# A change to a kernel

A Trainium2 kernel in raw Bass for eight cores. Each change is traced through the code before it is run; then its result is given, and at the end why.

## The inputs

From the reference program:

~~~python
D_MODEL = 1024
BATCH = 8
SEQ = 4096
DEPTH = 2
D_MIX = D_MODEL
D_A = D_MIX // 2
D_B = D_MIX - D_A
CHUNK = 128
H_A = 4
HD_A = D_A // H_A
H_B = 4
HD_B = D_B // H_B
CONV_W = 31
D_FF = 4 * D_MODEL
IN_COLS = 2 * D_A + 2 * D_B
EPS = 1e-6
def setup_inputs(seed: int = 0) -> dict:
    key = jax.random.key(seed)
    ks = jax.random.split(key, 20)
    f32 = jnp.float32
    nrm = lambda k, shape, scale: jax.random.normal(k, shape, f32) * scale
    return {
        "x": jax.random.normal(ks[0], (BATCH, SEQ, D_MODEL), f32),
        "norm1_g": 1.0 + nrm(ks[1], (DEPTH, D_MODEL), 0.05),
        "w_in": nrm(ks[2], (DEPTH, D_MODEL, IN_COLS), D_MODEL ** -0.5),
        "sgu_ln_g": 1.0 + nrm(ks[3], (DEPTH, D_A), 0.05),
        "sgu_ln_b": nrm(ks[4], (DEPTH, D_A), 0.02),
        "sgu_w": nrm(ks[5], (DEPTH, H_A, CHUNK, CHUNK), CHUNK ** -0.5),
        "sgu_b": 1.0 + nrm(ks[6], (DEPTH, H_A, CHUNK), 0.1),
        "conv_w": nrm(ks[7], (DEPTH, CONV_W, D_B), CONV_W ** -0.5),
        "conv_b": nrm(ks[8], (DEPTH, D_B), 0.02),
        "conv_ln_g": 1.0 + nrm(ks[9], (DEPTH, D_B), 0.05),
        "conv_ln_b": nrm(ks[10], (DEPTH, D_B), 0.02),
        "w_out": nrm(ks[11], (DEPTH, D_MIX, D_MODEL), D_MIX ** -0.5),
        "norm2_g": 1.0 + nrm(ks[12], (DEPTH, D_MODEL), 0.05),
        "w_ff1": nrm(ks[13], (DEPTH, D_MODEL, D_FF), D_MODEL ** -0.5),
        "w_ff2": nrm(ks[14], (DEPTH, D_FF, D_MODEL), D_FF ** -0.5),
        "final_g": 1.0 + nrm(ks[15], (D_MODEL,), 0.05),
    }
~~~

## The kernel

This version passes the check below. Parts that the changes do not touch are left out, as marked.

~~~python
import numpy as np
from contextlib import ExitStack
import concourse.bass as bass
import concourse.mybir as mybir
from concourse.bass_utils import run_bass_kernel_spmd
F32 = mybir.dt.float32
BF16 = mybir.dt.bfloat16
AF = mybir.ActivationFunctionType
ALU = mybir.AluOpType
AX = mybir.AxisListType
D = 1024
T = 4096
TB = 1024
NB = T // TB
DFF = 4096
EPS = 1e-6
NSLOT = 8
KW = 31
PH = 4
NM = TB // PH
NQ = (KW - 1 + PH - 1) // PH + 1
HALO = NQ - 1
NS = NQ * PH
O_G1, O_G2, O_GF, O_SLG, O_SLB, O_CB, O_CG, O_CBE = 0, 16, 32, 40, 48, 56, 88, 120
NPV = 152
T_WS, T_BIAS, T_TAP = 0, 1024, 2048
NPT = 2048 + 32 * NS
LI = 2
SLOTS = 8
FILLS = [("wi", 2), ("wi", 3), ("wi", 1), ("wi", 0)] + [("tap", g) for g in range(4)] + [("wo", 0), ("wo", 1)]
SEVEN = FILLS[:]
# ... lines 32 to 35 left out
KEPT_NO = {f: k for k, f in enumerate(FILLS)}
V_BANK = (0, 1, 3, 1, 0, 1, 4, 5)
MEAN_BANK = (2, 0, 3, 3)
VAR_BANK = (2, 6)
U_BANK = ((2, 3), (3, 7), (7, 6), (0, 1))
SGU_BANK = ((1, 5), (4, 2), (5, 3), (2, 5))
OUT_BANK = (4, 0, 7, 6, 2, 1, 3)
def seven(i, q):
    return i >= LI and q > 0
def fills_of(i):
    return SEVEN if i >= LI else FILLS
ALL_FILLS = [(i, f) for i in range(LI * NB) for f in fills_of(i)]
PLACE = {key: n for n, key in enumerate(ALL_FILLS)}
def slot_of(i, *fill):
    return PLACE[(i, fill)] % SLOTS
# ... lines 51 to 61 left out
def fill_before(i, *fill):
    n = PLACE[(i, fill)] - SLOTS
    return ALL_FILLS[n] if n >= 0 else None
def slot_before(i, *fill):
    prior = fill_before(i, *fill)
    return done_with(*prior) if prior else None
def following(na, nb):
    out = [[] for _ in range(na)]
    ia = ib = 0
    while ia < na or ib < nb:
        if ib >= nb or (ia < na and ia * nb <= ib * na):
            ia += 1
        else:
            out[ia - 1].append(ib)
            ib += 1
    return out
class Counts:
    def __init__(self, nc, stack, known):
        self.nc, self.stack, self.known = nc, stack, known
        self.handle, self.value, self.now = {}, {}, {}
    def sem(self, kind):
        if kind not in self.handle:
            self.handle[kind] = self.stack.enter_context(self.nc.semaphore("s_" + kind))
        return self.handle[kind]
    def tick(self, kind, *key, by=1):
        self.value[kind] = self.value.get(kind, 0) + by
        self.now[(kind,) + key] = self.value[kind]
        return self.sem(kind), by
    def dma(self, kind, *key):
        return self.tick(kind, *key, by=16)
class Waits:
    def __init__(self, engine, counts):
        self.engine, self.counts, self.seen = engine, counts, {}
    def wait_ge(self, kind, *key):
        v = self.counts.known.get((kind,) + key)
        if v is None:
            assert not self.counts.known, (kind,) + key
            return
        if self.seen.get(kind, 0) < v:
            self.engine.wait_ge(self.counts.sem(kind), v)
            self.seen[kind] = v
def build_once(known):
    nc = bass.Bass("TRN2", target_bir_lowering=False)
    xT = nc.dram_tensor("xT", [D, T], F32, kind="ExternalInput").ap()
    w_in = nc.dram_tensor("w_in", [2 * D, 2048], F32, kind="ExternalInput").ap()
    w_out = nc.dram_tensor("w_out", [2 * D, D], F32, kind="ExternalInput").ap()
    w_ff1 = nc.dram_tensor("w_ff1", [2 * D, DFF], F32, kind="ExternalInput").ap()
    w_ff2 = nc.dram_tensor("w_ff2", [2 * DFF, D], F32, kind="ExternalInput").ap()
    pv_d = nc.dram_tensor("pv", [128, NPV], F32, kind="ExternalInput").ap()
    pt_d = nc.dram_tensor("pt", [128, NPT], F32, kind="ExternalInput").ap()
    outT = nc.dram_tensor("outT", [D, T], F32, kind="ExternalOutput").ap()
    tapd = nc.dram_tensor("tapd", [8, 128, 4096], BF16, kind="Internal").ap()
    spd = nc.dram_tensor("spd", [4, PH, 128, NM], BF16, kind="Internal").ap()
    gad = nc.dram_tensor("gad", [4, PH, 128, NM], BF16, kind="Internal").ap()
    wbd = nc.dram_tensor("wbd", [LI, len(FILLS), 128, 4096], BF16, kind="Internal").ap()
    ssd = nc.dram_tensor("ssd", [LI, 4, 2, 128, 4096], BF16, kind="Internal").ap()
    st = ExitStack()
    C = Counts(nc, st, known)
    def sb(name, shape, dt):
        return st.enter_context(nc.sbuf_tensor(name, shape, dt))
    X = sb("X", [128, 8, TB], F32)
    H = sb("H", [128, 8, TB], BF16)
    MIX = sb("MIX", [128, 8, TB], BF16)
    U = sb("U", [128, 4, TB], BF16)
    VN = sb("VN", [128, 8, 512], BF16)
    Fb = sb("F", [128, 2, 8, 512], BF16)
    GP = sb("GP", [128, 4, PH, HALO + NM], BF16)
    TAIL = sb("TAIL", [128, 2, 4, PH, HALO], BF16)
    SIG = sb("SIG", [128, 2, 512], F32)
    RT = sb("RT", [128, 2, 512], F32)
    SQ = sb("SQ", [128, 2, 1024], BF16)
    CS = sb("CS", [128, 2, NM], BF16)
    NSD = sb("NSD", [128, 2, 512], F32)
    W = sb("W", [128, SLOTS, 8, 512], BF16)
    TP8 = sb("TP8", [128, 32, 128], BF16)
    NSF = sb("NSF", [128, 512], F32)
    PV = sb("PV", [128, NPV], F32)
    TAPS = sb("TAPS", [128, 32, NS], BF16)
    MASK = sb("MASK", [128, 32], BF16)
    WM = sb("WM", [128, 8, 128], BF16)
    ADD = sb("ADD", [128, 8, 128], F32)
    ONESB = sb("ONESB", [128, 128], BF16)
    SEL = sb("SEL", [128, 128], BF16)
    ONESJ = sb("ONESJ", [128, 128], BF16)
    NEGJ = sb("NEGJ", [128, 128], BF16)
    CBS = sb("CBS", [128, 8], F32)
    CBC = sb("CBC", [128, 32], F32)
    ST = sb("ST", [128, 8, 6], F32)
    MV = sb("MV", [128, 8, 2], F32)
    SDV = sb("SDV", [128, 8], F32)
    RV = sb("RV", [128, 8], F32)
    EPSC = sb("EPSC", [128, 1], F32)
    WARM = sb("WARM", [128, 1], F32)
    PSA = st.enter_context(nc.psum_tensor("ps", [128, 4096], F32))
    def bank(b, n=1):
        return PSA[:, b * 512:(b + n) * 512]
# ... lines 158 to 162 left out
    PT = F_f32[:, 0:NPT]
    NJF = F_f32[:, NPT:NPT + 128]
    def gv(tc):
        return F_f32[:, tc * 512:(tc + 1) * 512]
    def cc_buf(gi):
        return (MIX_f32[:, 0:1024], MIX_f32[:, 1024:2048], SIGf, NSDf)[gi]
    def tsl(tt):
        return slice(tt * 512, (tt + 1) * 512)
    def chunks(ap):
        return ap.rearrange("p (c j m) -> p c j m", c=4, j=PH)
    def phases(ap):
        return ap.rearrange("p j (c m) -> p c j m", c=4)
    def mixv(kc, tt):
        return MIX[:, kc, :].rearrange("p (j m) -> p j m", j=PH)[:, :, tt * 128:(tt + 1) * 128]
    def pvc(off, i):
        return PV[:, off + i: off + i + 1]
    def xs(dc, tt):
        return X[:, dc, tsl(tt)]
    def ms(dc, tt):
        return MIX_f32[:, dc * 512:(dc + 1) * 512]
    def sqbuf(name, dc):
        return X2[:, dc, :] if name == "u" else VN[:, dc, :]
    def sqfirst(name):
        flat = (U if name == "u" else VN)[:].rearrange("p a b -> p (a b)")
        return flat[:, 0:1024].bitcast(F32)
    SQ_F32 = SQ[:].rearrange("p a b -> p (a b)").bitcast(F32)
    def sqpart(name, dc):
        return sqfirst(name) if dc == 0 else SQ_F32[:, (dc % 2) * 512:(dc % 2) * 512 + 512]
    def half(slot, k):
        return W[:, slot, 4 * k:4 * k + 4, :].rearrange("p a b -> p (a b)")
    VNf = VN[:].rearrange("p a b -> p (a b)")
    GPf = GP[:].rearrange("p a b c -> p (a b c)")
    def product(name):
        return (VNf[:, 0:2048], VNf[:, 2048:4096], GPf[:, 0:2048], GPf[:, 2048:4096])[name - 1]
    Uf32 = U[:].rearrange("p a b -> p (a b)").bitcast(F32)
    def part(name, j, q=0):
        if name == "rc" and q == 3:
            return Uf32[:, (j % 2) * 512:(j % 2) * 512 + 512]
        return {"p1": SQ_F32[:, (j % 2) * 512:(j % 2) * 512 + 512], "u2": SIG[:, j % 2, :], "u3": RT[:, j % 2, :],
                "rc": NSD[:, j % 2, :]}[name]
    def f_event(i, q, tt, hc):
        return ("fa" if seven(i, q) and (tt or hc >= 4) else "f", i, q, tt, hc)
    def added(i, n, tt):
        return tt == 1 if n == "n2" else n == "nf" or i % LI > 0
    NADD = 4
    def tapflat(slot):
        return W[:, slot, :, :].rearrange("p a b -> p (a b)")
    def mean_ap(gi):
        return RT[:, gi // 2, (gi % 2) * NM:(gi % 2 + 1) * NM]
    relu_slots = [SIG[:, 0, :], SIG[:, 1, :], RT[:, 0, :], RT[:, 1, :]]
    NL = LI * NB
    def place(i):
        return i // LI, i % LI
    def is_last(i):
        return i % LI == LI - 1
    def has_more(i):
        return is_last(i) and i + 1 < NL
    def carry_of(i):
        if i == 0:
            return []
        if i % LI:
            return [("ss1", 1), ("h1", 8)]
        return [("fs", 1), ("fx", 10), ("xr", 8)]
    def expand(parts):
        return [(n, k) for n, c in parts for k in range(c)]
    def tensor_program():
        pe, on = nc.tensor, Waits(nc.tensor, C)
        emptied = {}
        turn = {"banks": [0, 1, 2, 3, 4, 5], "k": 0}
        def set_banks(banks):
            turn["banks"], turn["k"] = banks, 0
        def next_bank():
            b = turn["banks"][turn["k"] % len(turn["banks"])]
            turn["k"] += 1
            return b
        def claim(b, *by):
            if b in emptied:
                on.wait_ge(*emptied[b])
            emptied[b] = by
        def weights_in(i, *fill):
            if i == 0 and fill[0] == "wi" and fill[1] >= 2:
                return
            if fill[0] == "tap":
                if i >= LI:
                    on.wait_ge("tapld%d" % fill[1], i)
                return
            on.wait_ge("w%d" % slot_of(i, *fill), i, fill)
        def norm_sum(i, n, tt, buf):
            b = 6 + tt
            claim(b, "ln", i, n, tt)
            first = NADD if added(i, n, tt) else 0
            for dc in range(first, 8):
                if dc == first and first:
                    on.wait_ge("sqadd", i, n, tt, NADD)
                else:
                    on.wait_ge("sq", i, n, tt, dc)
                mm = pe.matmul(bank(b), lhsT=ONESB[:], rhs=sqbuf(buf, dc), start=(dc == first), stop=(dc == 7))
            mm.then_inc(*C.tick("ss", i, n, tt))
# ... lines 261 to 292 left out
        def v_mm(i, tc):
            s = slot_of(i, "wi", 1)
            weights_in(i, "wi", 1)
            b = V_BANK[tc]
            claim(b, "gv", i, tc)
            for dc in range(8):
                on.wait_ge("h", i, "n1", tc // 4, dc)
                mm = pe.matmul(bank(b), lhsT=H[:, dc, tc * 128:(tc + 1) * 128], rhs=W[:, s, dc, :],
                               start=(dc == 0), stop=(dc == 7))
            mm.then_inc(*C.tick("v", i, tc))
        def u_mm(i, cc, tt):
            s = slot_of(i, "wi", 0)
            weights_in(i, "wi", 0)
            b = U_BANK[cc][tt]
            claim(b, "ug", i, cc, tt)
            for dc in range(8):
                mm = pe.matmul(bank(b), lhsT=W[:, s, dc, cc * 128:(cc + 1) * 128], rhs=H[:, dc, tsl(tt)],
                               start=(dc == 0), stop=(dc == 7))
            mm.then_inc(*C.tick("u", i, cc, tt))
# ... lines 312 to 331 left out
        def conv_mean(i, gi):
            b = MEAN_BANK[gi]
            claim(b, "cmean", i, gi)
            on.wait_ge("csum", i, gi)
            pe.matmul(bank(b)[:, 0:NM], lhsT=NEGJ[:], rhs=CS[:, gi % 2, :], start=True,
                      stop=True).then_inc(*C.tick("mean", i, gi))
        def conv_var(i, pair):
            b = VAR_BANK[pair]
            claim(b, "cln", i, pair)
            for k in range(2):
                on.wait_ge("csq", i, 2 * pair + k)
                for a in range(PH):
                    mm = pe.matmul(bank(b)[:, k * NM:(k + 1) * NM], lhsT=ONESJ[:],
                                   rhs=SQ[:, k, a * NM:(a + 1) * NM], start=(a == 0), stop=(a == PH - 1))
            mm.then_inc(*C.tick("var", i, pair))
# ... lines 347 to 369 left out
        def wout_whole(i, tt, dco):
            b = next_bank()
            claim(b, "xo", i, tt, dco)
            wout_mm(i, tt, dco, b, range(8))
        def ff1_mm(i, q, tt, hc):
            s = slot_of(i, "w1", q, hc // 4)
            weights_in(i, "w1", q, hc // 4)
            b = next_bank()
            claim(b, "f", i, q, tt, hc)
            ff1_bank[(i, q, tt, hc)] = b
            for dc in range(8):
                on.wait_ge("h", i, "n2", tt, dc)
                mm = pe.matmul(bank(b), lhsT=W[:, s, dc, (hc % 4) * 128:(hc % 4 + 1) * 128], rhs=H[:, dc, tsl(tt)],
                               start=(dc == 0), stop=(dc == 7))
            mm.then_inc(*C.tick("ff1", i, q, tt, hc))
# ... lines 385 to 388 left out
            def of(slot, k, j):
                return [W[:, slot, 4 * k + kc, j * 128:(j + 1) * 128] for kc in range(4)]
            def tile(k, tt):
                return [H[:, 4 * k + kc, tsl(tt)] for kc in range(4)]
            def summed(name):
                return [product(name)[:, kc * 512:(kc + 1) * 512] for kc in range(4)]
            def multiply(kind, j, b, lhs, rhs, start):
                for kc in range(4):
                    mm = pe.matmul(bank(b), lhsT=lhs[kc], rhs=rhs[kc], start=start and kc == 0,
                                   stop=kc == 3, skip_group_check=True)
                mm.then_inc(*C.tick("product", kind, i, q, j))
            def p1(j):
                claim(banks[3 * (j % 2)], "f", i, q, 0, j)
                multiply("p1", j, banks[3 * (j % 2)], of(w[0], 0, j), tile(0, 0), True)
            def p6(j):
                claim(banks[3 * (j % 2) + 1], "combined", "c21", i, q, j)
                multiply("p6", j, banks[3 * (j % 2) + 1], of(w[2], 1, j), summed(2), True)
            def p5(j):
                claim(banks[3 * (j % 2) + 2], "combined", "c12", i, q, j)
                multiply("p5", j, banks[3 * (j % 2) + 2], of(w[2], 0, j), summed(1), True)
            def p2(j):
                on.wait_ge("p1c", i, q, j)
                multiply("p2", j, banks[3 * (j % 2)], of(w[0], 1, j), tile(1, 0), False)
            def p7(j):
                on.wait_ge("combined", "u2", i, q, j)
                multiply("p7", j, banks[3 * (j % 2) + 1], of(w[3], 0, j), summed(3), False)
            def p4(j):
                on.wait_ge("combined", "u3", i, q, j)
                multiply("p4", j, banks[3 * (j % 2) + 1], of(w[1], 1, j), summed(4), False)
            def p3(j):
                on.wait_ge("combined", "c22", i, q, j)
                multiply("p3", j, banks[3 * (j % 2) + 2], of(w[3], 1, j), tile(1, 1), False)
# ... lines 421 to 458 left out
        def ff2_mm(i, q, tt, dco):
            b = next_bank()
            claim(b, "xf", i, q, tt, dco)
            ff2_part(i, q, tt, dco, b, (0, 1, 2, 4, 5, 6, 3, 7) if seven(i, q) else range(8), True, True)
        on.wait_ge("sel")
        claim(0, "jones")
        pe.matmul(bank(0)[:, 0:128], lhsT=SEL[:], rhs=SEL[:], start=True, stop=True).then_inc(*C.tick("selmm"))
        on.wait_ge("ones")
        norm_sum(0, "n1", 0, "u")
        for i in range(NL):
# ... lines 469 to 476 left out
            for gi in range(4 if i else 0):
                gated(i, 0, gi)
                for k in fol[gi]:
                    if carry[k][0] == "ss1":
                        norm_sum(i, "n1", 1, "u")
                    if carry[k][0] == "fs":
                        norm_sum(i - 1, "nf", 1, "v")
            for gi in range(4):
                gated(i, 1, gi)
            if i == 0:
                on.wait_ge("cbs")
                on.wait_ge("njf")
                claim(2, "cbc")
                pe.matmul(bank(2)[:, 0:8], lhsT=NJF, rhs=CBS[:], start=True, stop=True).then_inc(*C.tick("cbm"))
                on.wait_ge("wm")
                for hf in range(2):
                    claim(6 + hf, "add")
                    pe.matmul(bank(6 + hf), lhsT=ONESB[:], rhs=WM[:, hf * 4:hf * 4 + 4, :].rearrange("p a t -> p (a t)"),
                              start=True, stop=True).then_inc(*C.tick("wsum", hf))
            if i < LI:
                on.wait_ge("jones")
# ... lines 498 to 533 left out
            for dco in range(8):
                wout_whole(i, 1, dco)
                if dco == 0:
                    norm_sum(i, "n2", 0, "v")
            for q in range(3):
                if seven(i, q):
                    seven_quarter(i, q)
                for hc in range(0 if seven(i, q) else 8):
                    ff1_mm(i, q, 0, hc)
                    if q == 0 and hc == 1:
                        norm_sum(i, "n2", 1, "u")
                for hc in range(0 if seven(i, q) else 8):
                    ff1_mm(i, q, 1, hc)
                pre = expand([("sq", 8), ("ss", 1)]) if more and q == 2 else []
                fol = following(16, len(pre))
                for k in range(16):
                    if not seven(i, q) or k >= 3:
                        ff2_mm(i, q, k // 8, k % 8)
                    for j in fol[k]:
                        if pre[j][0] == "ss":
                            norm_sum(i + 1, "n1", 0, "u")
            if seven(i, 3):
                seven_quarter(i, 3)
                for dco in range(3, 8):
                    ff2_mm(i, 3, 0, dco)
                for dco in range(8):
                    ff2_mm(i, 3, 1, dco)
                    if dco == 1:
                        if last:
                            norm_sum(i, "nf", 0, "v")
                        else:
                            norm_sum(i + 1, "n1", 0, "u")
                if more:
                    norm_sum(i + 1, "n1", 1, "u")
            else:
                for hc in range(8):
                    ff1_mm(i, 3, 0, hc)
                for dco in range(8):
                    ff2_mm(i, 3, 0, dco)
                side = side_of(i)
                fol = following(8, len(side))
                for hc in range(8):
                    ff1_mm(i, 3, 1, hc)
                    for j in fol[hc]:
                        if side[j][0] == "fs":
                            norm_sum(i, "nf", 0, "v")
                        elif side[j][0] == "ss0":
                            norm_sum(i + 1, "n1", 0, "u")
                        elif side[j][0] == "ss1":
                            norm_sum(i + 1, "n1", 1, "u")
                for dco in range(8):
                    ff2_mm(i, 3, 1, dco)
        norm_sum(NL - 1, "nf", 1, "v")
    def side_of(i):
        if not is_last(i):
            return expand([("none", 1), ("ss0", 1), ("h0", 8)])
        return expand([("none", 1), ("fs", 1), ("fx", 10)] + ([("sq1", 8), ("ss1", 1)] if has_more(i) else []))
    def scalar_program():
        act, on = nc.scalar, Waits(nc.scalar, C)
        prev = {"norm": None, "seven": None}
        def square(i, n, tt, dc, src, buf):
            if src is ms:
                on.wait_ge("xm%d" % dc, i, tt)
            elif i == 0 and n == "n1":
                on.wait_ge("x%d%d" % (tt, dc), 0)
            elif n == "n2":
                on.wait_ge("xo", i, tt, dc)
            else:
                on.wait_ge("xf", i if n == "nf" else i - 1, 3, tt, dc)
            if dc == 0:
                if i == 0 and n == "n1":
                    pass
                elif buf == "v":
                    if n == "n2":
                        on.wait_ge("sgu", i, 3, 1)
                    else:
                        on.wait_ge("ss", i, "n2" if tt == 0 else "nf", 0)
                        if seven(i, 3) and n != "n2":
                            on.wait_ge("product", "p3", i, 3, 3)
                        elif i < LI and n != "n2":
                            on.wait_ge("st0", i, 3)
                else:
                    if n == "n2":
                        on.wait_ge("sgu2", i, 3, 1)
                    else:
                        on.wait_ge("ss", *((i - 1, "n2", 1) if tt == 0 else (i, "n1", 0)))
            if added(i, n, tt) and dc <= NADD:
                if dc in (1, 2):
                    if prev["norm"]:
                        on.wait_ge("sqadd", *prev["norm"], dc + 2)
                    if prev["seven"]:
                        on.wait_ge("fa", *prev["seven"], 0, 7)
                elif dc >= 3:
                    on.wait_ge("sqadd", i, n, tt, dc - 2)
                if dc == NADD:
                    prev["norm"] = (i, n, tt)
                out = sqpart(buf, dc)
            else:
                out = sqbuf(buf, dc)
            if dc == 0 and buf == "u" and prev["seven"]:
                on.wait_ge("f", *prev["seven"], 0, 3)
            act.activation(out=out, in_=src(dc, tt), func=AF.Square).then_inc(*C.tick("sq", i, n, tt, dc))
        def rstd(i, n, tt, ns, free=None):
            on.wait_ge("eps")
            on.wait_ge("ss", i, n, tt)
            if free is not None:
                on.wait_ge(*free)
            if prev["seven"]:
                on.wait_ge("f", *prev["seven"], 0, 3)
            act.activation(out=ns, in_=bank(6 + tt), func=AF.Ln, bias=EPSC[:], scale=1.0 / D).then_inc(*C.tick("ln", i, n, tt))
            on.wait_ge("ln", i, n, tt)
            act.activation(out=ns, in_=ns, func=AF.Exp, scale=-0.5).then_inc(*C.tick("rstd", i, n, tt))
        def rstd1(i, tt):
            rstd(i, "n1", tt, NSD[:, tt, :], ("h", i - 1, "n2", tt, 7) if i else None)
        def rstdf(i, tt):
            free = ("fin", i, 0, 7) if tt else (("fin", i - LI, 1, 7) if i >= LI else None)
            rstd(i, "nf", tt, NSF[:], free)
        def warm(func):
            act.activation(out=WARM[:], in_=EPSC[:], func=func)
        def tanh(i, tt, gi):
            on.wait_ge("proj", i, tt, gi)
            if tt == 0 and gi < 2 and i > 0:
                on.wait_ge(*(("fa", i - 1, 3, 1, 3) if seven(i - 1, 3) else ("f", i - 1, 3, 1, 7)))
            elif tt or gi >= 2:
                on.wait_ge("glu", i, *((tt, gi - 2) if gi >= 2 else (0, gi + 2)))
            act.activation(out=SIG[:, gi % 2, :], in_=bank(proj_banks.get((i, tt, gi), (0, 0))[1]), func=AF.Sigmoid
                           ).then_inc(*C.tick("tanh", i, tt, gi))
        def v_gelu(i, tc):
            on.wait_ge("v", i, tc)
            if i == 0:
                on.wait_ge("add")
                on.wait_ge("wm")
                on.wait_ge("tapcast")
            elif tc == 0:
                on.wait_ge("ff2", i - 1, 3, 1, 7)
            act.activation(out=gv(tc), in_=bank(V_BANK[tc]), func=AF.Gelu).then_inc(*C.tick("gv", i, tc))
        def u_gelu(i, cc, tt):
            on.wait_ge("u", i, cc, tt)
            if cc == 0:
                on.wait_ge("ss", i, "n1", 1)
            act.activation(out=U[:, cc, tsl(tt)], in_=bank(U_BANK[cc][tt]),
                           func=AF.Gelu).then_inc(*C.tick("ug", i, cc, tt))
        def conv_mean(i, gi):
            on.wait_ge("mean", i, gi)
            if i > 0 and gi == 0:
                on.wait_ge(*(("fa", i - 1, 3, 1, 7) if seven(i - 1, 3) else ("f", i - 1, 3, 1, 7)))
            act.activation(out=mean_ap(gi), in_=bank(MEAN_BANK[gi])[:, 0:NM],
                           func=AF.Identity).then_inc(*C.tick("cmean", i, gi))
        def conv_sq(i, gi):
            on.wait_ge("evac", i, gi)
            if gi >= 2:
                on.wait_ge("var", i, 0)
            elif i > 0:
                on.wait_ge("sgu2", i - 1, 3, 1)
            act.activation(out=SQ[:, gi % 2, :], in_=cc_buf(gi), func=AF.Square).then_inc(*C.tick("csq", i, gi))
        def ln_conv(i, p):
            on.wait_ge("eps")
            on.wait_ge("var", i, p)
            on.wait_ge("evac", i, 2 * p + 1)
            act.activation(out=RT[:, p, :], in_=bank(VAR_BANK[p]), func=AF.Ln, bias=EPSC[:],
                           scale=1.0 / 128.0).then_inc(*C.tick("cln", i, p))
            on.wait_ge("cln", i, p)
            act.activation(out=RT[:, p, :], in_=RT[:, p, :], func=AF.Exp, scale=-0.5).then_inc(*C.tick("crstd", i, p))
        def ln_v(i, p):
            ts = slice(4 * p, 4 * p + 4)
            on.wait_ge("vstat", i, 4 * p + 3)
            act.activation(out=SDV[:, ts], in_=MV[:, ts, 1], func=AF.Ln, bias=EPSC[:],
                           scale=1.0).then_inc(*C.tick("vln", i, p))
            on.wait_ge("vln", i, p)
            if i > 0:
                on.wait_ge("vn", i - 1, 4 * p + 3)
            act.activation(out=RV[:, ts], in_=SDV[:, ts], func=AF.Exp, scale=-0.5).then_inc(*C.tick("vrstd", i, p))
# ... lines 706 to 715 left out
        def relu(i, q, tt, hc):
            k = (q * 16 + tt * 8 + hc)
            on.wait_ge("ff1", i, q, tt, hc)
            if k >= 4:
                p = k - 4
                on.wait_ge("f", i, p // 16, (p // 8) % 2, p % 8)
            elif k < 2:
                on.wait_ge("silu", i, 2)
            else:
                on.wait_ge("cnorm", i, 3)
            act.activation(out=relu_slots[k % 4], in_=bank(ff1_bank.get((i, q, tt, hc), 0)),
                           func=AF.Relu).then_inc(*C.tick("relu", i, q, tt, hc))
        def relu_square(i, q, name, j, tt, hc):
            v = part(name, j)
            act.activation(out=v, in_=v, func=AF.Relu).then_inc(*C.tick("relua", i, q, tt, hc))
            on.wait_ge("relua", i, q, tt, hc)
            on.wait_ge("ff2", i, q - 1, tt, 7)
            act.activation(out=Fb[:, tt, hc, :], in_=v, func=AF.Square).then_inc(*C.tick("fa", i, q, tt, hc))
        def seven_relu(i, q):
            for j in range(5):
                if j < 4:
                    on.wait_ge("product", "p1", i, q, j)
                    if j >= 2:
                        on.wait_ge("fa", i, q, 0, 4 + j - 2)
                    else:
                        on.wait_ge("sqadd", *prev["norm"], NADD)
                        if q >= 2:
                            on.wait_ge("fa", i, q - 1, 0, 4 + j + 2)
                    act.activation(out=part("p1", j), in_=bank(seven_bank.get((i, q), [0] * 6)[3 * (j % 2)]),
                                   func=AF.Identity).then_inc(*C.tick("p1c", i, q, j))
                if j:
                    on.wait_ge("combined", "c22", i, q, j - 1)
                    relu_square(i, q, "u3", j - 1, 1, 4 + j - 1)
                    on.wait_ge("combined", "c21", i, q, j - 1)
                    relu_square(i, q, "p1", j - 1, 0, 4 + j - 1)
                if j < 4:
                    on.wait_ge("product", "p2", i, q, j)
                    if j >= 2:
                        on.wait_ge("f", i, q, 0, j - 2)
                    elif q == 2:
                        on.wait_ge("f", i, 1, 0, j + 2)
                    elif q == 3:
                        on.wait_ge("ss", i, "n2", 1)
                        if has_more(i):
                            on.wait_ge("ss", i + 1, "n1", 0)
                    else:
                        on.wait_ge("h", i, "n2", 1, 7)
                    act.activation(out=part("rc", j, q), in_=bank(seven_bank.get((i, q), [0] * 6)[3 * (j % 2)]),
                                   func=AF.Relu).then_inc(*C.tick("relu", i, q, 0, j))
                if j:
                    on.wait_ge("combined", "c12", i, q, j - 1)
                    relu_square(i, q, "u2", j - 1, 1, j - 1)
            prev["seven"] = (i, q)
        def n2_rstd(i, tt):
            rstd(i, "n2", tt, NSD[:, tt, :], ("silu", i, 3))
# ... lines 771 to 773 left out
        for i in range(NL):
            more, last = has_more(i), is_last(i)
            carry = expand(carry_of(i))
            fol = following(4, len(carry))
            for gi in range(4):
                tanh(i, 0, gi)
                if i == 0 and gi == 3:
                    for dc in range(8):
                        square(0, "n1", 1, dc, xs, "v")
                    rstd1(0, 1)
                for k in fol[gi]:
                    what, dc = carry[k]
                    if what == "ss1":
                        rstd1(i, 1)
                    elif what == "fs":
                        rstdf(i - 1, 1)
# ... lines 790 to 824 left out
            for cc in range(4):
                u_gelu(i, cc, 1)
            for dco in range(8):
                square(i, "n2", 0, dco, xs, "v")
            for dco in range(8):
                square(i, "n2", 1, dco, xs, "u")
                if dco == 0:
                    n2_rstd(i, 0)
            for q in range(3):
                if seven(i, q):
                    seven_relu(i, q)
                for hc in range(0 if seven(i, q) else 8):
                    relu(i, q, 0, hc)
                    if q == 0 and hc == 1:
                        n2_rstd(i, 1)
                for hc in range(0 if seven(i, q) else 8):
                    relu(i, q, 1, hc)
                if more and q == 2:
                    for dc in range(8):
                        square(i + 1, "n1", 0, dc, ms, "u")
                    rstd(i + 1, "n1", 0, NSD[:, 0, :], ("h", i, "n2", 0, 7))
            if seven(i, 3):
                seven_relu(i, 3)
                for dco in range(8):
                    if last:
                        square(i, "nf", 0, dco, xs, "v")
                    else:
                        square(i + 1, "n1", 0, dco, xs, "u")
                if last:
                    rstdf(i, 0)
                else:
                    rstd1(i + 1, 0)
                for dco in range(8):
                    if more:
                        square(i + 1, "n1", 1, dco, ms, "u")
                    if last:
                        square(i, "nf", 1, dco, xs, "v")
                    else:
                        square(i + 1, "n1", 1, dco, xs, "u")
                if more:
                    rstd1(i + 1, 1)
            else:
                for hc in range(8):
                    relu(i, 3, 0, hc)
                for dco in range(8):
                    if last:
                        square(i, "nf", 0, dco, xs, "v")
                    else:
                        square(i + 1, "n1", 0, dco, xs, "u")
                side = side_of(i)
                fol = following(8, len(side))
                for hc in range(8):
                    relu(i, 3, 1, hc)
                    for j in fol[hc]:
                        what, dc = side[j]
                        if what == "fs":
                            rstdf(i, 0)
                        elif what == "sq1":
                            square(i + 1, "n1", 1, dc, ms, "u")
                        elif what == "ss0":
                            rstd1(i + 1, 0)
                        elif what == "ss1":
                            rstd1(i + 1, 1)
                for dco in range(8):
                    if last:
                        square(i, "nf", 1, dco, xs, "v")
                    else:
                        square(i + 1, "n1", 1, dco, xs, "u")
        rstdf(NL - 1, 1)
    def vector_program():
        dve, on = nc.vector, Waits(nc.vector, C)
        def norm_h(i, n, tt, dc, src):
            l = i % LI
            on.wait_ge("pv", 0)
            on.wait_ge("rstd", i, n, tt)
            if n == "n2":
                on.wait_ge("u", i, 3, tt)
            elif i > 0:
                on.wait_ge(*(("product", "p3", i - 1, 3, 3) if seven(i - 1, 3) else ("ff1", i - 1, 3, tt, 7)))
            if src is ms:
                on.wait_ge("xm%d" % dc, i, tt)
            ho, ns, xa = H[:, dc, tsl(tt)], NSD[:, tt, :], src(dc, tt)
            dve.scalar_tensor_tensor(out=ho, in0=xa, scalar=pvc(O_G1 if n == "n1" else O_G2, l * 8 + dc), in1=ns,
                                     op0=ALU.mult, op1=ALU.mult).then_inc(*C.tick("h", i, n, tt, dc))
        def sq_add(i, n, tt, k, buf):
            if not added(i, n, tt):
                return
            on.wait_ge("sq", i, n, tt, k)
            if k > 1:
                on.wait_ge("sqadd", i, n, tt, k - 1)
            out = sqbuf(buf, NADD) if k == NADD else sqfirst(buf)
            dve.tensor_tensor(out=out, in0=sqfirst(buf), in1=sqpart(buf, k),
                              op=ALU.add).then_inc(*C.tick("sqadd", i, n, tt, k))
        def final_x(i, tt, dc):
            on.wait_ge("rstd", i, "nf", tt)
            on.wait_ge("sq", i, "nf", tt, dc)
            on.wait_ge("xf", i, 3, tt, dc)
            dve.scalar_tensor_tensor(out=xs(dc, tt), in0=xs(dc, tt), scalar=pvc(O_GF, dc), in1=NSF[:], op0=ALU.mult,
                                     op1=ALU.mult).then_inc(*C.tick("fin", i, tt, dc))
        def final_step(i, tt, k):
            if k % 5 < 4:
                final_x(i, tt, (k // 5) * 4 + k % 5)
        def gate(i, tt, gi):
            on.wait_ge("tanh", i, tt, gi)
            if i and not is_last(i):
                on.wait_ge("h", i, "n1", 1, 7)
                on.wait_ge("h", i, "n1", 1, 3)
            if i and is_last(i):
                on.wait_ge("wout", i - 1, 1, 7)
            dve.tensor_tensor(out=phases(mixv(4 + gi, tt)), in0=chunks(SIG[:, gi % 2, :]),
                              in1=chunks(bank(proj_banks.get((i, tt, gi), (0, 0))[0])), op=ALU.mult).then_inc(*C.tick("glu", i, tt, gi))
# ... lines 936 to 1011 left out
        def conv_norm(i, gi):
            on.wait_ge("crstd", i, gi // 2)
            on.wait_ge("csq", i, gi)
            c3 = cc_buf(gi).rearrange("p (a m) -> p a m", a=PH)
            rs = mean_ap(gi).unsqueeze(1).to_broadcast([128, PH, NM])
            dve.tensor_tensor(out=c3, in0=c3, in1=rs, op=ALU.mult).then_inc(*C.tick("cnorm", i, gi))
        def v_stat(i, tc):
            on.wait_ge("gv", i, tc)
            if i > 0:
                on.wait_ge("vln", i - 1, tc // 4)
            dve.bn_stats(out=ST[:, tc, :], in_=gv(tc)).then_inc(*C.tick("vst", i, tc))
            on.wait_ge("vst", i, tc)
            dve.bn_aggr(out=MV[:, tc, :], in_=ST[:, tc, :]).then_inc(*C.tick("vstat", i, tc))
        def v_norm(i, tc):
# ... lines 1026 to 1032 left out
            elif is_last(i - 1):
                on.wait_ge("ss", i - 1, "nf", 1)
            else:
                on.wait_ge("ss", i - 1, "n2", 0)
            dve.tensor_scalar(out=VN[:, tc, :], in0=gv(tc), scalar1=MV[:, tc, 0:1], scalar2=RV[:, tc:tc + 1],
                              op0=ALU.subtract, op1=ALU.mult).then_inc(*C.tick("vn", i, tc))
# ... lines 1039 to 1058 left out
        def wout_add(i, tt, dco):
            on.wait_ge("wout", i, tt, dco)
            if i % LI == 0:
                on.wait_ge("x%d%d" % (tt, dco), i)
            else:
                on.wait_ge("sq", i, "n1", tt, dco)
            dve.tensor_tensor(out=chunks(xs(dco, tt)), in1=chunks(xs(dco, tt)),
                              in0=bank(wout_bank.get((i, tt, dco), 0)).rearrange("p (j c m) -> p c j m", j=PH, c=4),
                              op=ALU.add).then_inc(*C.tick("xo", i, tt, dco))
        def ff1_mul(i, q, tt, hc):
            on.wait_ge("relu", i, q, tt, hc)
            if q:
                on.wait_ge("ff2", i, q - 1, tt, 7)
            else:
                on.wait_ge("vn", i, 7)
            dve.tensor_tensor(out=Fb[:, tt, hc, :], in0=bank(ff1_bank.get((i, q, tt, hc), 0)),
                              in1=relu_slots[(q * 16 + tt * 8 + hc) % 4], op=ALU.mult).then_inc(*C.tick("f", i, q, tt, hc))
        def weight_sum(i, q, k):
# ... lines 1077 to 1079 left out
            if k == 1:
                on.wait_ge("ss", i, "n2", 0)
                if q >= 2:
                    on.wait_ge("st0", i, q - 1)
# ... lines 1084 to 1093 left out
        def tile_sum(i, k):
            if k == 1:
                on.wait_ge("h", i, "n2", 1, 7)
                on.wait_ge("ss", i, "n2", 0)
            else:
                on.wait_ge("tsum", i, k - 1)
# ... lines 1100 to 1102 left out
            def quarter(k, tt):
                return H[:, 4 * k:4 * k + 4, tsl(tt)]
            def v(name):
                return product(name).rearrange("p (a b) -> p a b", a=4)
# ... lines 1107 to 1109 left out
        def seven_add(kind, i, q, j, b, add, out):
            dve.tensor_tensor(out=out, in0=bank(seven_bank.get((i, q), [0] * 6)[3 * (j % 2) + b]), in1=add,
                              op=ALU.add).then_inc(*C.tick("combined", kind, i, q, j))
        def seven_sums(i, q):
            for j in range(5):
                if j:
                    on.wait_ge("product", "p7", i, q, j - 1)
                    if j >= 3:
                        on.wait_ge("fa", i, q, 1, 4 + j - 3)
                    elif q >= 2:
                        on.wait_ge("fa", i, q - 1, 1, 4 + j + 1)
                    else:
                        on.wait_ge("f", i, 0, 1, 7)
                    seven_add("u3", i, q, j - 1, 1, part("p1", j - 1), part("u3", j - 1))
                    on.wait_ge("combined", "u3", i, q, j - 1)
                    on.wait_ge("product", "p5", i, q, j - 1)
                    seven_add("c22", i, q, j - 1, 2, part("u3", j - 1), part("u3", j - 1))
                if j < 4:
                    on.wait_ge("product", "p6", i, q, j)
                    on.wait_ge("p1c", i, q, j)
                    if j >= 2:
                        on.wait_ge("fa", i, q, 1, j - 2)
                    elif q >= 2:
                        on.wait_ge("fa", i, q - 1, 1, j + 2)
                    else:
                        on.wait_ge("f", i, 0, 1, 7)
                    seven_add("u2", i, q, j, 1, part("p1", j), part("u2", j))
                if j:
                    on.wait_ge("product", "p4", i, q, j - 1)
                    seven_add("c21", i, q, j - 1, 1, part("p1", j - 1), part("p1", j - 1))
                if j < 4:
                    on.wait_ge("relu", i, q, 0, j)
                    on.wait_ge("ff2", i, q - 1, 0, 7)
                    dve.tensor_tensor(out=Fb[:, 0, j, :], in0=bank(seven_bank.get((i, q), [0] * 6)[3 * (j % 2)]),
                                      in1=part("rc", j, q), op=ALU.mult).then_inc(*C.tick("f", i, q, 0, j))
                if j:
                    on.wait_ge("product", "p3", i, q, j - 1)
                    on.wait_ge("combined", "u2", i, q, j - 1)
                    seven_add("c12", i, q, j - 1, 2, part("u2", j - 1), part("u2", j - 1))
        def ff2_add(i, q, tt, dco):
            on.wait_ge("ff2", i, q, tt, dco)
            if q == 0:
                on.wait_ge("sq", i, "n2", tt, dco)
                on.wait_ge("h", i, "n2", tt, dco)
            else:
                on.wait_ge("xf", i, q - 1, tt, dco)
            dve.tensor_tensor(out=xs(dco, tt), in0=bank(ff2_bank.get((i, q, tt, dco), 0)), in1=xs(dco, tt),
                              op=ALU.add).then_inc(*C.tick("xf", i, q, tt, dco))
# ... lines 1158 to 1167 left out
        for i in range(NL):
# ... lines 1169 to 1242 left out
            for dco in range(8):
                wout_add(i, 0, dco)
                if 2 <= dco <= NADD + 1:
                    sq_add(i, "n2", 0, dco - 1, "v")
            for dco in range(8):
                wout_add(i, 1, dco)
                if 2 <= dco <= NADD + 1:
                    sq_add(i, "n2", 1, dco - 1, "u")
                if 2 <= dco <= 5:
                    norm_h(i, "n2", 0, 2 * dco - 4, xs)
                    norm_h(i, "n2", 0, 2 * dco - 3, xs)
            for q in range(3):
                fol = following(8, 9)
                if seven(i, q):
                    seven_sums(i, q)
                for hc in range(0 if seven(i, q) else 8):
                    ff1_mul(i, q, 0, hc)
                    if q == 0:
                        for k in fol[hc]:
                            if k:
                                norm_h(i, "n2", 1, k - 1, xs)
                for hc in range(0 if seven(i, q) else 8):
                    ff1_mul(i, q, 1, hc)
                    if q in (1, 2) and hc % 2:
                        weight_sum(i, q, hc // 2 + 1)
                for k in range(16):
                    if q == 0 and seven(i, 1) and k in (2, 5, 8, 11):
                        tile_sum(i, k // 3 + 1)
                    ff2_add(i, q, k // 8, k % 8)
                    if more and q == 2 and 2 <= k <= 2 * NADD and k % 2 == 0:
                        sq_add(i + 1, "n1", 0, k // 2, "u")
            if seven(i, 3):
                seven_sums(i, 3)
                for dco in range(8):
                    ff2_add(i, 3, 0, dco)
                    if more:
                        norm_h(i + 1, "n1", 0, dco, ms)
                    if 2 <= dco <= NADD + 1:
                        if last:
                            sq_add(i, "nf", 0, dco - 1, "v")
                        else:
                            sq_add(i + 1, "n1", 0, dco - 1, "u")
                for dco in range(8):
                    ff2_add(i, 3, 1, dco)
                    if dco >= 4:
                        for k in (2 * dco - 8, 2 * dco - 7):
                            if last:
                                final_x(i, 0, k)
                            else:
                                norm_h(i + 1, "n1", 0, k, xs)
                    if 3 <= dco <= NADD + 2:
                        if last:
                            sq_add(i, "nf", 1, dco - 2, "v")
                        else:
                            sq_add(i + 1, "n1", 1, dco - 2, "u")
                if more:
                    for dco in (4, 5, 6, 7, 0, 1, 2, 3):
                        norm_h(i + 1, "n1", 1, dco, ms)
            else:
                for hc in range(8):
                    ff1_mul(i, 3, 0, hc)
                    if nb == 0 and hc >= 4:
                        weight_sum(i, 3, hc - 3)
                for dco in range(8):
                    ff2_add(i, 3, 0, dco)
                    if more:
                        norm_h(i + 1, "n1", 0, dco, ms)
                    if 2 <= dco <= NADD + 1:
                        if last:
                            sq_add(i, "nf", 0, dco - 1, "v")
                        else:
                            sq_add(i + 1, "n1", 0, dco - 1, "u")
                side = side_of(i)
                fol = following(8, len(side))
                for hc in range(8):
                    ff1_mul(i, 3, 1, hc)
                    for j in fol[hc]:
                        what, k = side[j]
                        if what == "fx":
                            final_step(i, 0, k)
                        elif what == "h0":
                            norm_h(i + 1, "n1", 0, k, xs)
                        elif what == "sq1" and 1 <= k <= NADD:
                            sq_add(i + 1, "n1", 1, k, "u")
                for dco in range(8):
                    ff2_add(i, 3, 1, dco)
                    if more:
                        norm_h(i + 1, "n1", 1, dco, ms)
                    if 2 <= dco <= NADD + 1:
                        if last:
                            sq_add(i, "nf", 1, dco - 1, "v")
                        else:
                            sq_add(i + 1, "n1", 1, dco - 1, "u")
        for k in range(10):
            final_step(NL - 1, 1, k)
# ... lines 1338 to 1345 left out
        def masks():
            gp.memset(MASK[:], 1.0).then_inc(*C.tick("mz", 0))
            on.wait_ge("mz", 0)
            gp.affine_select(out=MASK[:], in_=MASK[:], pattern=[[-PH, 32]], compare_op=ALU.is_ge, fill=0.0, base=0,
                             channel_multiplier=1).then_inc(*C.tick("mz", 1))
            on.wait_ge("mz", 1)
            gp.affine_select(out=MASK[:], in_=MASK[:], pattern=[[PH, 32]], compare_op=ALU.is_ge, fill=0.0, base=PH - 1,
                             channel_multiplier=-1).then_inc(*C.tick("mask"))
            gp.memset(TAIL[:], 0.0).then_inc(*C.tick("tailzero"))
# ... lines 1355 to 1411 left out
    def sync_program():
        sp, on = nc.sync, Waits(nc.sync, C)
        def x_load(i, tt, dc):
            nb = i // LI
            if i > 0:
                on.wait_ge("out%d%d" % (tt, dc // 4), i - 1)
            t0 = nb * TB + tt * 512
            sp.dma_start(out=xs(dc, tt), in_=xT[dc * 128:(dc + 1) * 128, t0:t0 + 512]).then_inc(*C.dma("x%d%d" % (tt, dc), i))
        def x_ahead(i, tt, dc):
            nb = i // LI
            t0 = nb * TB + tt * 512
            if tt == 0:
                on.wait_ge("wout", i - 1, 1, 7)
            else:
                on.wait_ge("h", i, "n1", 0, dc)
            sp.dma_start(out=ms(dc, tt), in_=xT[dc * 128:(dc + 1) * 128, t0:t0 + 512]).then_inc(*C.dma("xm%d" % dc, i, tt))
        def spread_out(i, gi):
            on.wait_ge("glu", i, 1, gi)
            sp.dma_start(out=spd[gi].rearrange("a (c j) m -> (a c) (j m)", j=PH),
                         in_=MIX[:, 4 + gi, :]).then_inc(*C.dma("sout%d" % gi, i))
# ... lines 1432 to 1442 left out
        def gather_out(i, gi):
            on.wait_ge("silu", i, gi)
            sp.dma_start(out=gad[gi].rearrange("a p m -> p a m"),
                         in_=GP[:, gi, :, HALO:HALO + NM]).then_inc(*C.dma("gout%d" % gi, i))
        def gather_in(i, gi):
            on.wait_ge("gout%d" % gi, i)
            sp.dma_start(out=MIX[:, 4 + gi, :],
                         in_=gad[gi].rearrange("a (c j) m -> (a c) (j m)", j=PH)).then_inc(*C.dma("gather%d" % gi, i))
        def keep(i, *fill):
            s = slot_of(i, *fill)
            if i == 0 and fill[0] == "wi" and fill[1] >= 2:
                for kc in range(8):
                    on.wait_ge("wk%d" % kc, 0)
            else:
                on.wait_ge("w%d" % s, i, fill)
            sp.dma_start(out=wbd[i, KEPT_NO[fill]], in_=tapflat(s)).then_inc(*C.dma("ws%d" % s, i, fill))
        def keep_sums(i, q):
            on.wait_ge("sums", i, q, 2)
            sp.dma_start(out=ssd[i, q, 0], in_=VNf[:, 0:4096]).then_inc(*C.dma("st0", i, q))
            on.wait_ge("sums", i, q, 4)
            sp.dma_start(out=ssd[i, q, 1], in_=GPf[:, 0:4096]).then_inc(*C.dma("st1", i, q))
        def out_store(i, tt, hf):
            nb = i // LI
            c0 = nb * TB + tt * 512
            on.wait_ge("fin", i, tt, hf * 4 + 3)
            dst = outT.rearrange("(dc p) t -> p dc t", p=128)[:, hf * 4:hf * 4 + 4, c0:c0 + 512]
            sp.dma_start(out=dst, in_=X[:, hf * 4:hf * 4 + 4, tsl(tt)]).then_inc(*C.dma("out%d%d" % (tt, hf), i))
# ... lines 1470 to 1538 left out
        for tt in range(2):
# ... lines 1540 to 1550 left out
def build_program():
    _, counts = build_once({})
    nc, _ = build_once(counts)
    return nc
# ... lines 1555 to 1562 left out
    def phase(a):
        return np.repeat(f(a).reshape(32, 32).T, PH, axis=0)
# ... lines 1565 to 1584 left out
_CACHE = {}
def kernel(**inputs):
    x = np.asarray(inputs["x"], dtype=np.float32)
    B = x.shape[0]
# ... lines 1589 to 1604 left out
~~~

## The check

Each version is built for the chip and then run in the instruction-level simulator with its race detector on. The run must end, and the outputs must be finite and agree with the reference within bounds. A version can fail by a data race, a semaphore race, a deadlock, NaN or inf, wrong values, a read of memory that it has not written, or a refusal by the build. The simulator fills memory that was never written with NaN and refuses most reads of bytes that still belong to an earlier tile.

## Change 1, to the kernel above

~~~diff
--- before.py
+++ after.py
@@ -203,7 +203,9 @@
     def f_event(i, q, tt, hc):
         return ("fa" if seven(i, q) and (tt or hc >= 4) else "f", i, q, tt, hc)
     def added(i, n, tt):
-        return tt == 1 if n == "n2" else n == "nf" or i % LI > 0
+        if n == "n1":
+            return i % LI > 0 and not (tt == 1 and seven(i - 1, 3))
+        return tt == 1 if n == "n2" else True
     NADD = 4
     def tapflat(slot):
         return W[:, slot, :, :].rearrange("p a b -> p (a b)")
@@ -558,13 +560,13 @@
                     ff2_mm(i, 3, 0, dco)
                 for dco in range(8):
                     ff2_mm(i, 3, 1, dco)
+                    if more and dco == 0:
+                        norm_sum(i + 1, "n1", 1, "u")
                     if dco == 1:
                         if last:
                             norm_sum(i, "nf", 0, "v")
                         else:
                             norm_sum(i + 1, "n1", 0, "u")
-                if more:
-                    norm_sum(i + 1, "n1", 1, "u")
             else:
                 for hc in range(8):
                     ff1_mm(i, 3, 0, hc)
@@ -846,23 +848,24 @@
             if seven(i, 3):
                 seven_relu(i, 3)
                 for dco in range(8):
+                    if more and dco >= 4:
+                        square(i + 1, "n1", 1, 2 * dco - 8, ms, "u")
+                        square(i + 1, "n1", 1, 2 * dco - 7, ms, "u")
                     if last:
                         square(i, "nf", 0, dco, xs, "v")
                     else:
                         square(i + 1, "n1", 0, dco, xs, "u")
+                if more:
+                    rstd1(i + 1, 1)
                 if last:
                     rstdf(i, 0)
                 else:
                     rstd1(i + 1, 0)
                 for dco in range(8):
-                    if more:
-                        square(i + 1, "n1", 1, dco, ms, "u")
                     if last:
                         square(i, "nf", 1, dco, xs, "v")
                     else:
                         square(i + 1, "n1", 1, dco, xs, "u")
-                if more:
-                    rstd1(i + 1, 1)
             else:
                 for hc in range(8):
                     relu(i, 3, 0, hc)
@@ -1275,29 +1278,32 @@
                 seven_sums(i, 3)
                 for dco in range(8):
                     ff2_add(i, 3, 0, dco)
-                    if more:
-                        norm_h(i + 1, "n1", 0, dco, ms)
-                    if 2 <= dco <= NADD + 1:
+                    if more and dco < 4:
+                        norm_h(i + 1, "n1", 0, 2 * dco, ms)
+                        norm_h(i + 1, "n1", 0, 2 * dco + 1, ms)
+                    if 4 <= dco <= NADD + 3:
                         if last:
-                            sq_add(i, "nf", 0, dco - 1, "v")
+                            sq_add(i, "nf", 0, dco - 3, "v")
                         else:
-                            sq_add(i + 1, "n1", 0, dco - 1, "u")
+                            sq_add(i + 1, "n1", 0, dco - 3, "u")
                 for dco in range(8):
                     ff2_add(i, 3, 1, dco)
                     if dco >= 4:
                         for k in (2 * dco - 8, 2 * dco - 7):
-                            if last:
+                            if more:
+                                norm_h(i + 1, "n1", 1, (k + 4) % 8, ms)
+                            elif last:
                                 final_x(i, 0, k)
                             else:
                                 norm_h(i + 1, "n1", 0, k, xs)
-                    if 3 <= dco <= NADD + 2:
-                        if last:
-                            sq_add(i, "nf", 1, dco - 2, "v")
-                        else:
-                            sq_add(i + 1, "n1", 1, dco - 2, "u")
+                    if last and 2 <= dco <= 3:
+                        sq_add(i, "nf", 1, dco - 1, "v")
+                if last:
+                    for k in range(3, NADD + 1):
+                        sq_add(i, "nf", 1, k, "v")
                 if more:
-                    for dco in (4, 5, 6, 7, 0, 1, 2, 3):
-                        norm_h(i + 1, "n1", 1, dco, ms)
+                    for k in range(8):
+                        final_x(i, 0, k)
             else:
                 for hc in range(8):
                     ff1_mul(i, 3, 0, hc)
~~~

### Trace

1. Hunks in order.
 - `added`: "n1" is now false for tt=1 when `seven(i - 1, 3)`, that is n1 of layers 3, 5, 7. This touches `sqbuf`/`sqpart` targets and `first` in `norm_sum`.
 - Tensor: for `more`, `norm_sum(i + 1, "n1", 1, "u")` (bank 7) moves from after the tt=1 ff2 loop to after its dco=0.
 - Scalar: the `ms` squares of n1 tt=1 move in front of nf-0 squares 4..7, two at a time; `rstd1(i + 1, 1)` (NSD[:,1]) moves ahead of `rstdf(i, 0)`.
 - Vector: n1-0 `norm_h` runs two per dco in dco 0..3; first-half `sq_add` moves to dco 4..7; n1-1 `norm_h` moves into dco 4..7 of the second half; nf-1 `sq_add` runs at dco 2, 3 and after the loop; for `more`, `final_x(i, 0, k)` moves to the end.

2. Which i take each path? NL=8, `seven` needs i>=2. The changed branch runs for i=2..7: `more` for 3 and 5, not last for 2, 4, 6, last without more for 7. Layer 1 keeps the else branch, whose `side_of` contains "sq1"; its n1 is for i+1=2, even, so `added` is False before and after. n1 of layer 1 has `seven(0, 3)` False, so it stays added, matching the else branch's `sq_add(i + 1, "n1", 1, ...)` at i=0.

3. Do writers and readers agree for the newly unadded n1 tt=1 (layers 3, 5, 7)? `square` takes `out = sqbuf(buf, dc)` for dc 0..7. `norm_sum` has first=0 and waits "sq" for each dc. The removed vector branch was the only printed caller of `sq_add` for these keys, and `sq_add` would return anyway. All eight squares are written before they are read.

4. Can those squares overwrite live U data? n1-0 uses `sqfirst("u")` (the first 2048 bytes of U) and `sqbuf` 4..7. At dc=0 the tt=1 square waits `"ss", (i, "n1", 0)`, so the sum has read everything, sqadd 4 included. For `rc` at q=3, also in U, dc=0 still waits `"f", *prev["seven"], 0, 3`. Dropping the dc 1..4 waits loses only protection of SQ, which these squares no longer write.

5. What does `prev["norm"]` name afterwards? For i=2 it stays (3,"n1",0) and not (3,"n1",1). The next added norm waits sqadd 3 and 4 of that key, which exist. SQ slots were last read by that key, so the guard names the true last reader.

6. The `more` case, i=3, run by hand. At q=2, ACT squares n1-0 of layer 4 and writes rstd to NSD[:,0]. In the first half DVE runs ff2_add 0, h 0, h 1; ff2_add 1, h 2, h 3; up to h 6, h 7 at dco 3. Each waits `product p3` of layer 3, so H has no remaining reader. PE matmuls complete in order, as the Trainium skill's TensorE page states.

7. Does the tt=1 load clobber `ms`, which ignores tt? `x_ahead(4,1,dc)` waits `"h", i, "n1", 0, dc`. That norm_h waited rstd, hence ss, hence all eight n1-0 squares. Both readers of MIX are finished. ACT and DVE wait the second `xm%d` count, issued only after the first was consumed, so two loads cannot fill one count together.

8. Is there a cycle in the first half? ACT nf-0 dc 0 waits xf 0; dc 1, 2 wait old sqadds; dc 3 waits sqadd nf-0 1, issued by DVE at dco=4, which needs sq 1, already issued. Then come n1-1 squares 0, 1, needing xm loads after h 0, 1 at dco 0. nf-0 dc 4 waits sqadd 2 (DVE dco 5, needing sq 2). At dco 7 DVE wants sq 4, which lies behind n1-1 dc 0, 1 only. ACT's last squares wait xf 5, 6, 7. This runs forward.

9. PE: after ff2_mm(3,3,1,0), norm_sum n1-1 waits sq of n1-1 dc 7, behind nf-0 dc 6 on ACT, whose xf 6 comes from an ff2 already issued. Bank 7 is taken by `claim(b, "ln", ...)`, which waits its last evacuator. Even if an unseen rotation had given bank 7 to an ff2 tile, its add does not wait on n1-1: DVE's first tt=1 wait on that norm is at dco 4. Then ff2 dco 1, then norm_sum nf-0 with sqadd 4 and sq 5..7, all first-half work.

10. ACT next runs rstd1(4,1), fed after PE's dco 0, then rstdf(3,0), fed after dco 1. NSD[:,1] is free: `("h", i - 1, "n2", tt, 7)` and the f wait cover both earlier uses.

11. Second half: DVE dco=2 waits sq nf-1 1. ACT needs ss nf-0 (step 9) and xf tt=1 dc 0, 1, done at DVE dco 0, 1. dco=3 waits sq 2, needing xf 2, done. nf-1 dc 3 and 4 wait sqadd 1 and 2, issued at dco 2 and 3, so sqadd 3 and 4 after the loop are met. SQ slot 1 is reused by dc 3 only after sqadd 1; slot 0 by dc 4 after sqadd 2.

12. The index `(k + 4) % 8` gives 4,5,6,7,0,1,2,3, the old order, so `gate`'s wait on h n1-1 3 still covers the last reader of MIX. Every wait carries its recorded count, so v_mm's dc waits also stay correct.

13. Late `final_x(3,0,*)`: rstdf(3,1) overwrites NSF after `("fin", i, 0, 7)`. The DVE issues these before the next layer's carry "fx", so that wait can be met. For i=7 final_x stays at dco 4..7, with rstdf(7,0) ahead of nf-1 squares.

14. Could SP block? If `out_store(3,0,*)` stood before `x_ahead(4,1,dc)` on SP, the later fin would now close a cycle. The deciding lines of sync_program are left out. The old code bounds them: its sq_add nf-1 k=2 (DVE dco 4) needed xm tt=1 dc 0..2 before fin 3, which gates the store. At least those loads precede the store; the rest are unseen. No printed line shows a cycle.

15. Non-last branch, i=2: sq_add n1-0 at dco 4..7 completes before PE's norm_sum after tt=1 dco 1; norm_h n1-0 at dco 4..7 waits its rstd. n1-1 squares wait xf and ss n1-0. The "ss1" carry later sums all eight. `wout_add` waits sq n1, which still ticks for every dc.

16. Weighing: no printed line yields a race, a cycle or a wrong value. The riskiest new access is the early n1-1 `ms` square, closed by the `xm%d` wait and, in U, by the ss and f waits at dc=0. The unseen SP order is the remaining doubt. The forecast is a pass.

Verdict before the run: it passes the check (chance of passing: 86 in 100).

### Result

The version passed the check.

## Why change 1 passed

A near version deadlocked:

~~~text
DeadlockException: Deadlock detected!
simulate(): machine quiescent with 5 timeline(s) still parked — deadlock:
  Core 0: ACT waits for SP, SP waits for DVE, DVE waits for ACT.
  Core 0: ACT is stuck at I-17444 (EventSemaphore, just before kernel.py:637): s_xm3 (Sem207) is 48 and must be >= 64. SP I-25802 (DMACopy, kernel.py:1432) would add 16, but comes 1 instruction after I-25801, where SP is stuck; 2 more instructions would add to it.
[cut]
~~~

From that version to this one (the hunks that bear on the fault; one other is left out):

~~~diff
--- before.py
+++ after.py
@@ -849,13 +849,13 @@
                 seven_relu(i, 3)
                 for dco in range(8):
-                    if more and dco < 4:
-                        square(i + 1, "n1", 1, 2 * dco, ms, "u")
-                        square(i + 1, "n1", 1, 2 * dco + 1, ms, "u")
+                    if more and dco >= 4:
+                        square(i + 1, "n1", 1, 2 * dco - 8, ms, "u")
+                        square(i + 1, "n1", 1, 2 * dco - 7, ms, "u")
                     if last:
                         square(i, "nf", 0, dco, xs, "v")
                     else:
                         square(i + 1, "n1", 0, dco, xs, "u")
-                    if more and dco == 6:
-                        rstd1(i + 1, 1)
+                if more:
+                    rstd1(i + 1, 1)
                 if last:
                     rstdf(i, 0)
@@ -1279,26 +1279,27 @@
                 for dco in range(8):
                     ff2_add(i, 3, 0, dco)
-                    if more:
-                        norm_h(i + 1, "n1", 0, dco, ms)
-                    if 2 <= dco <= NADD + 1:
+                    if more and dco < 4:
+                        norm_h(i + 1, "n1", 0, 2 * dco, ms)
+                        norm_h(i + 1, "n1", 0, 2 * dco + 1, ms)
+                    if 4 <= dco <= NADD + 3:
                         if last:
-                            sq_add(i, "nf", 0, dco - 1, "v")
+                            sq_add(i, "nf", 0, dco - 3, "v")
                         else:
-                            sq_add(i + 1, "n1", 0, dco - 1, "u")
+                            sq_add(i + 1, "n1", 0, dco - 3, "u")
                 for dco in range(8):
                     ff2_add(i, 3, 1, dco)
-                    if more:
-                        norm_h(i + 1, "n1", 1, (dco + 4) % 8, ms)
-                    elif dco >= 4:
+                    if dco >= 4:
                         for k in (2 * dco - 8, 2 * dco - 7):
-                            if last:
+                            if more:
+                                norm_h(i + 1, "n1", 1, (k + 4) % 8, ms)
+                            elif last:
                                 final_x(i, 0, k)
                             else:
                                 norm_h(i + 1, "n1", 0, k, xs)
-                    if 3 <= dco <= NADD + 2:
-                        if last:
-                            sq_add(i, "nf", 1, dco - 2, "v")
-                        else:
-                            sq_add(i + 1, "n1", 1, dco - 2, "u")
+                    if last and 2 <= dco <= 3:
+                        sq_add(i, "nf", 1, dco - 1, "v")
+                if last:
+                    for k in range(3, NADD + 1):
+                        sq_add(i, "nf", 1, k, "v")
                 if more:
                     for k in range(8):
~~~

The tightest place is the chain ACT to SP to DVE in the first half at i=3. A square of n1 tt=1 reads `ms` and waits `on.wait_ge("xm%d" % dc, i, tt)`. SP issues that load only after `on.wait_ge("h", i, "n1", 0, dc)`, and DVE produces that h.

This version puts `norm_h(i + 1, "n1", 0, 2 * dco, ms)` and its partner under `dco < 4`, so all eight are issued before the first nf-0 `sq_add`, at dco 4. ACT starts the `ms` squares at dco 4, after nf-0 squares 0 to 3. The first `sq_add` needs only nf-0 square 1, which is ahead of every `ms` square.

The near version issued one norm_h per dco and `sq_add` from dco 2, while ACT placed `ms` squares 2 and 3 before nf-0 square 1. ACT then waits for xm3, SP for h 3, and DVE, which by its program order is at dco 2 in `sq_add` k=1 and so ahead of h 3, for nf-0 square 1. The message gives that triangle. Its 48 against 64 fits three finished loads on xm3 (layer 2 twice, layer 4 tt=0) and the missing layer 4 tt=1. The rule comes from the code: each engine's program is in order, so a wait must not need its own later instruction.

The trace in hindsight. The forecast was right. Step 8 decided it, together with step 6's "up to h 6, h 7 at dco 3": nf-0 squares 1 and 2 precede the `ms` squares, and all eight h precede `sq_add` 1. Recounting gives one false step, which did no harm: step 5 says that the guard on `prev["norm"]` names the true last reader of SQ. Before the next added norm, n2 tt=1 of layer 3, `conv_sq` has rewritten SQ, the matmuls of `conv_var` have read it, and `sgu` has written and read it after them; ACT's waits on "var" and, at dc=0, on `"sgu2", i, 3, 1` cover those readers, not the wait on sqadd. Step 16 ranks the data in `ms` and U as riskiest, while the near version broke on the wait order that step 8 had already closed.

Step 14 rested on the left-out `sync_program`. The pass settles its doubt: no out_store ahead of the loads closes a cycle in this build. Step 6's claim on the readers of H leans on the order inside the partly left-out `seven_quarter`; no race was reported there in the simulator. The chip was not run.

To carry over. When squares of a prefetched tile are moved between another norm's squares, list each engine's order and follow load, h, `sq_add` and square round the ring. Check that the h releasing each load is issued before any DVE wait on a square that stands behind that load's reader on ACT.
